# A change to a kernel

A Trainium2 kernel in raw Bass. Each change is traced through the code before it is run; then its result is given, and at the end why.

## The inputs

From the reference program:

~~~python
D_MODEL = 1024
BATCH = 1
SEQ = 512
DEPTH = 2
GRID_W = 64
CTX_LEN = 256
HEAD_DIM = 64
A_HEADS = 8
A_KV_HEADS = 2
A_GROUP = A_HEADS // A_KV_HEADS
A_BLOCK = 128
ROPE_THETA = 10000.0
B_HEADS = 8
NA_ROWS = 8
NA_COLS = 16
C_GROUPS = 4
C_GROUP_W = 128
BRANCH_W = 512
N_BRANCH = 3
D_FF = -(-8 * D_MODEL // (3 * 256)) * 256
IN_SIZES = (A_HEADS * HEAD_DIM, A_KV_HEADS * HEAD_DIM, A_KV_HEADS * HEAD_DIM,
            B_HEADS * HEAD_DIM, B_HEADS * HEAD_DIM, B_HEADS * HEAD_DIM,
            C_GROUPS * C_GROUP_W, N_BRANCH * D_MODEL)
IN_SPLITS = tuple(sum(IN_SIZES[:i + 1]) for i in range(len(IN_SIZES) - 1))
D_IN = sum(IN_SIZES)
DEEPNORM_ALPHA = (2.0 * DEPTH) ** 0.25
DEEPNORM_BETA = (8.0 * DEPTH) ** -0.25
LN_EPS = 1e-6
RMS_EPS = 1e-6
kernel_name = 'hybrid_gqa_natten_fnet_dit_block'
_drawn_inputs = setup_inputs
def setup_inputs(seed: int = 0) -> dict:
    key = jax.random.key(seed)
    ks = jax.random.split(key, 18)
    def nrm(k, shape, s):
        return jax.random.normal(k, shape, jnp.float32) * s
    D = D_MODEL
    return {
        'x': nrm(ks[0], (BATCH, SEQ, D), 1.0),
        'c': nrm(ks[1], (BATCH, D), 1.0),
        'ctx': nrm(ks[2], (BATCH, CTX_LEN, D), 1.0),
        'c_ctx': nrm(ks[3], (D,), 1.0),
        'w_ada': nrm(ks[4], (DEPTH, D, 6 * D), 0.5 * D ** -0.5),
        'b_ada': nrm(ks[5], (DEPTH, 6 * D), 0.02),
        'w_in': nrm(ks[6], (DEPTH, D, D_IN), D ** -0.5),
        'q_norm': 1.0 + nrm(ks[7], (DEPTH, HEAD_DIM), 0.02),
        'k_norm': 1.0 + nrm(ks[8], (DEPTH, HEAD_DIM), 0.02),
        'rpb': nrm(ks[9], (DEPTH, B_HEADS, 2 * NA_ROWS - 1, 2 * NA_COLS - 1), 0.2),
        'w_branch': nrm(ks[10], (DEPTH, N_BRANCH, BRANCH_W, D), BRANCH_W ** -0.5),
        'w_out': nrm(ks[11], (DEPTH, D, D), D ** -0.5 * DEEPNORM_BETA),
        'ln1_g': 1.0 + nrm(ks[12], (DEPTH, D), 0.02),
        'ln1_b': nrm(ks[13], (DEPTH, D), 0.02),
        'w_gu': nrm(ks[14], (DEPTH, D, 2 * D_FF), D ** -0.5),
        'w_down': nrm(ks[15], (DEPTH, D_FF, D), D_FF ** -0.5 * DEEPNORM_BETA),
        'ln2_g': 1.0 + nrm(ks[16], (DEPTH, D), 0.02),
        'ln2_b': nrm(ks[17], (DEPTH, D), 0.02),
    }
def setup_inputs(seed=0):
    import zlib
    import numpy as np
    out = dict(_drawn_inputs(seed))
    spreads = {}
    factors = {'ctx': 7.433,
     'c_ctx': 3.058,
     'b_ada': 5.739,
     'q_norm': 27.648,
     'k_norm': 26.454,
     'rpb': 24.152}
    for name, (base, spread) in spreads.items():
        noise = np.random.default_rng([zlib.crc32(name.encode()), seed]).standard_normal(out[name].shape)
        drawn = base * np.exp(spread * noise) if base else spread * noise
        out[name] = __import__('jax').numpy.asarray(drawn.astype(out[name].dtype))
    for name, factor in factors.items():
        out[name] = (out[name] * factor).astype(out[name].dtype)
    return out
~~~

## The kernel

This version passes the check below. Parts that the changes do not touch are left out, as marked.

~~~python
import concourse.bass as bass
from concourse import mybir
import math
import numpy as np
F32 = mybir.dt.float32
F32R = mybir.dt.float32r
I32 = mybir.dt.int32
ALU = mybir.AluOpType
ACT = mybir.ActivationFunctionType
AX = mybir.AxisListType
DEPTH = 2
D = 1024
LAT, CTX = 512, 256
P = 128
KD = D // P
LT, CT = LAT // P, CTX // P
ALLT = LT + CT
TOK = LAT + CTX
HALF = TOK // 2
HD = 64
# ... lines 21 to 25 left out
D_FF = 2816
FF = D_FF // P
UNIT = 8
HALF_UNIT = UNIT * P // 2
PARTS = ((0, 8), (8, 6), (14, 8))
# ... lines 31 to 42 left out
ADA_UNITS = 6 * D // P
ADA_SLOTS = 3
ORDER = (((0, 1), (3, 2), (4, 5)), ((0, 1), (2, 3), (4, 5)))
FILLS = 8
KEY_COPIES = 2 * 16
FILL_STEPS = 3 * KD
# ... lines 49 to 57 left out
MERGE_B_UNITS = (1, 2, 0, 3, 4, 5, 6, 7, 8, 9)
# ... lines 59 to 69 stand in the diff
FIRST_COLS = 5
FIRST_BY_ACT = (0, 3)
FIRST_STEPS = 12
FIRST_EVACS = KB + KB // 2
# ... lines 74 to 79 stand in the diff
ROPE_STEPS = ROTATE_STEPS + 3 + 2 * ALLT
# ... lines 81 to 83 left out
    def __init__(self, kind, layer, tiles, unit, units, part=None):
        self.kind, self.layer, self.tiles, self.unit, self.units, self.part = kind, layer, tiles, unit, units, part
        self.width = tiles * P
        self.first, self.chunks = 0, 0
        self.groups = ()
        self.at = {}
def plan():
    phases, unit = [], 0
    def add(kind, layer, tiles, units=0, part=None):
# ... lines 93 to 98 left out
    def add_part(name, layer, part, lead=0):
        first, chunks = PARTS[part]
# ... lines 101 to 115 left out
    for layer in range(DEPTH):
# ... lines 117 to 135 left out
    for ph in phases:
        ph.at = dict(counts)
# ... lines 138 to 144 left out
def linear_unit(ph, n):
# ... lines 146 to 151 stand in the diff
    return 3 * g + i if len(ph.groups[0]) < 4 else ph.groups[g][i]
# ... lines 153 to 162 left out
def increments(ph):
# ... lines 164 to 170 left out
        last, n = ends(ph), len(ph.groups)
# ... lines 172 to 201 left out
    if k == "attention":
        pairs = t // 2
        n, turns = HEADS * pairs, len(turn_order(ph))
        return {"part_folded": 2 * HEADS * ph.part, "scored": 2 * n, "max_part": 2 * n, "max_ready": 2 * n, "probs": 2 * n, "inverse": 2 * n, "p_ready": 2 * n,
# ... lines 206 to 211 stand in the diff
    if k == "down":
        return {"summed": KD}
    raise ValueError(k)
def build(nc, x_in, ctx_in, cond, cond_cols, w_first, w_ada, b_ada, stream, qk_gain, norm_rows, bias, ident_in,
          rope_in, dft_ch, dft_lat, dft_ctx, scratch, cond_scratch, out):
    phases, n_units = plan()
    base = (nc.sbuf_base + 63) // 64 * 64
    end = nc.sbuf_top
    cursor = [base]
    def sb(name, shape, dtype=F32, at=None):
        size = (2 if dtype == mybir.dt.bfloat16 else 4) * int(np.prod(shape[1:]))
        if at is None:
            at = cursor[0]
            cursor[0] += (size + 63) // 64 * 64
        assert at + size <= end, (name, at + size - end)
        return nc.alloc_sbuf_tensor_at(name, shape, dtype, offset=at)
    K = 1024
    raw = sb("raw", [P, 2, UNIT * P])
    w_hi = sb("w_hi", [P, 2, UNIT * P], F32R)
    w_lo = sb("w_lo", [P, 2, UNIT * P], F32R)
    h_hi = sb("h_hi", [P, KD, TOK], F32R)
    H_LO = cursor[0]
    h_lo_at = cursor[0]
    h_lo = sb("h_lo", [P, KD, TOK], F32R)
    ACC = cursor[0]
# ... lines 237 to 239 left out
    mods = sb("mods", [P, DEPTH * ADA_UNITS, 2])
    mods_v = mods[:, :, :].rearrange("p (l s k) c -> p l s k c", l=DEPTH, s=6)
    ada_bias = sb("ada_bias", [P, DEPTH * ADA_UNITS])
# ... lines 243 to 258 left out
    R = cursor[0]
# ... lines 260 to 297 left out
    xr = sb("xr", [P, ALLT, D], at=R + 72 * K)
    hid_hi = sb("hid_hi", [P, 8, TOK], F32R, at=R + 24 * K)
# ... lines 300 to 309 stand in the diff
    first_cond = sb("first_cond", [P, 2, D], at=R + 64 * K)
    first_ada = sb("first_ada", [P, 2 * (KD - FIRST_COLS), D], at=ACC)
# ... lines 312 to 314 left out
    ps = nc.alloc_psum_tensor("ps", [P, 8, 512], F32)
    def span(bank, width, start=0):
        n = (start + width + 511) // 512
        return ps[:, bank:bank + n, :].rearrange("p a b -> p (a b)")[:, start:start + width]
    def pair_out(c, part, run):
        first, _, count = run
        return o_sb[:, c, part, QUERY_START * first:QUERY_START * (first + count)]
    def pair_sum(branch, j, run):
        _, first, count = run
# ... lines 324 to 327 left out
    def product(bank, width, rows=slice(0, P)):
        return ps[rows, bank:bank + 2, 0:HALF] if width > LAT else ps[rows, bank, 0:width]
    def halves(cols, width):
        return cols.rearrange("p (a b) -> p a b", b=HALF) if width > LAT else cols
# ... lines 332 to 345 left out
    def S(name):
        if name not in sems:
            sems[name] = nc.alloc_semaphore(name)
        return sems[name]
    raw_ready = [[nc.alloc_semaphore(f"raw_ready{s}{half}") for half in range(2)] for s in range(2)]
# ... lines 351 to 355 left out
    def after(ph, n=1):
        return phases[phases.index(ph) + n]
    PRIMED = ("gated", "branch_read", "merged", "projected", "silu", "hidden", "summed", "added",
              "evacuated", "ada_used")
    def at(ph, name):
        return ph.at.get(name, 0) + (PRIME if name in PRIMED else 0)
    def wait(eng, name, count):
        if count > 0:
            eng.wait_ge(S(name), count)
# ... lines 365 to 370 stand in the diff
    block = nc.Block()
    with block:
        @block.sync
# ... lines 374 to 380 stand in the diff
            def load_ada(kind, first, count):
                for u in range(first, first + count):
                    if u - ADA_SLOTS >= ADA_FIRST:
                        sp.wait_ge(S("ada_used"), PRIME - ADA_FIRST + u - ADA_SLOTS + 1)
# ... lines 385 to 395 left out
            def load_rows(ph, u):
                step = u - ph.unit
                if step == 3:
                    sp.wait_ge(S("merged"), at(ph, "merged"))
                    if at(ph, "shifted"):
# ... lines 401 to 407 stand in the diff
                for g, first in enumerate((4, 10)):
                    i = step - first
                    if 0 <= i < len(ph.groups[g]):
# ... lines 411 to 438 stand in the diff
            def load_first(k):
                sp.dma_start(first_raw[k][:, :, :].rearrange("p a b -> p (a b)"), w_first[k, :, :]).then_inc(first_ready[k], 16)
# ... lines 441 to 446 left out
            for t in range(ALLT):
                src = x_in[t * P:(t + 1) * P, :] if t < LT else ctx_in[(t - LT) * P:(t - LT + 1) * P, :]
# ... lines 449 to 458 left out
            for u in range(n_units):
# ... lines 460 to 466 stand in the diff
                if u >= 2:
# ... lines 468 to 474 stand in the diff
                    nc.gpsimd.tensor_tensor(w_lo[:, u % 2, cols], raw[:, u % 2, cols], w_hi[:, u % 2, cols].bitcast(F32),
                                            ALU.subtract).then_inc(S("lo_made"), 1)
# ... lines 477 to 527 left out
        def _(act):
# ... lines 529 to 537 left out
            def split(u, s):
                for half in range(2):
# ... lines 540 to 545 stand in the diff
                if use:
                    use()
                if not isinstance(u, int) or u + 2 < n_units:
                    split(u + 2, s)
# ... lines 550 to 727 left out
            def piece(ph, what, h, part):
# ... lines 729 to 731 left out
                for x in range(2):
                    rows = slice(HD * x, HD * x + HD)
                    if what == "q":
                        dst, src = q_st[0][h][x][rows, a:b], ps[rows, turn_bank(ph, order), 0:b - a]
                    else:
                        dst, src = k_hh[0][rows, h, a:b], ps[HD * h:HD * h + HD, turn_bank(ph, order), 0:b - a]
                    last = nc.scalar.activation(dst, src, ACT.Copy)
                last.then_inc(S("hi_out"), 1)
            def merge_c(ph):
                nxt = after(ph)
                for n in range(12):
                    c = 2 * (n // 3) + n % 3
                    def use():
                        act.wait_ge(S("merged"), at(ph, "merged") + c - 3)
# ... lines 746 to 753 stand in the diff
            def merge_a(ph):
# ... lines 755 to 895 left out
            def bridge(ph):
# ... lines 897 to 985 left out
                else:
# ... lines 987 to 992 left out
                    applied(ph, 1)
# ... lines 994 to 1000 stand in the diff
                            act.wait_ge(S("hidden"), at(ph, "hidden") + 2 * i + c - 1)
                            nc.scalar.activation(halves(silu_g[:, c, 0:ph.width], ph.width), product(chunk_bank(ph, c), ph.width), ACT.Silu
                                                 ).then_inc(S("silu"), 1)
# ... lines 1004 to 1009 stand in the diff
            for ph in phases:
                {"first_norm": first_norm, "modulate": modulate, "fourier_in": fourier_in, "tokens_a": tokens_a,
# ... lines 1012 to 1014 left out
        def _(dve):
            prime(dve, ("branch_read", "merged", "hidden", "summed", "added", "ada_used"))
# ... lines 1017 to 1023 stand in the diff
                            dve.wait_ge(S("ada_half"), u + 1 - ADA_FIRST)
                        nc.vector.scalar_tensor_tensor(
                            ada_unused[kind][:, :], ada_raw[kind][:, u % ADA_SLOTS, :], 1.0, ada_cond[kind][:, c, :],
                            ALU.mult, ALU.mult, accum_out=mods[:, u:u + 1, c]).then_inc(S(done), 1)
            def ada_three(kind, n):
# ... lines 1029 to 1036 stand in the diff
                count = [start]
                def step(*instructions):
                    for instruction in instructions:
                        count[0] += 1
                        instruction.then_inc(S(name), 1)
                    dve.wait_ge(S(name), count[0])
                return step
# ... lines 1044 to 1145 left out
                    nc.vector.tensor_copy(h_hi[:, k, a:b], turned_columns(ph, k, 0, b - a)).then_inc(S("h_hi"), 1)
# ... lines 1147 to 1205 left out
                        nc.vector.tensor_copy(h_hi[:, k, a:b], some).then_inc(S("h_hi"), 1)
                        dve.wait_ge(S("h_hi"), at(ph, "h_hi") + n)
                        nc.vector.tensor_tensor(h_lo[:, k, a:b], some, h_hi[:, k, a:b].bitcast(F32), ALU.subtract).then_inc(S("h_lo"), 1)
# ... lines 1209 to 1214 left out
            def heads_view(ph, a, t):
# ... lines 1216 to 1227 stand in the diff
                sums = var_s[:, :].rearrange("p (t h) -> p t h", t=ALLT)
                step(nc.vector.memset(var_s[:, :], 1.0))
                dve.wait_ge(S("rope_loaded"), 16 * (ph.layer + 1))
                for n, (g, scale) in enumerate(((0, QSCALE), (1, QSCALE), (2, 1.0), (3, 1.0))):
                    last = nc.vector.scalar_tensor_tensor(
                        rope_g[:, n, :, :], rope[:, n % 2, :, :], scale,
                        gain[:, ph.layer, g, :].unsqueeze(1).broadcast_to([P, ALLT, HD]), ALU.mult, ALU.mult)
                step(last)
# ... lines 1236 to 1241 stand in the diff
                    sq, _ = heads_view(ph, rope_t[t % 2][:, :], t)
# ... lines 1243 to 1248 left out
            def piece(ph, what, h, part):
# ... lines 1250 to 1252 left out
                for x in range(2):
                    rows, other = slice(HD * x, HD * x + HD), slice(HD * (1 - x), HD * (2 - x))
# ... lines 1255 to 1282 left out
                            def of(v, q):
                                return v.rearrange("p h (a q d) -> p h a q d", a=2, q=2)[:, :, :, q, :]
# ... lines 1285 to 1312 left out
            def merge_c(ph):
                w = ph.width
                def pair(chunk, c):
# ... lines 1316 to 1318 left out
                        dve.wait_ge(S("unit_done"), ph.unit + 3 * (c // 2) + 3)
# ... lines 1320 to 1340 stand in the diff
                nc.vector.tensor_tensor(halves(gate, w), halves(gate, w), product(bank, w), ALU.mult).then_inc(S("branch_read"), 1)
# ... lines 1342 to 1516 left out
            def chunk_of_hidden(ph, n, c, count, a, b, bank, wide, gate=silu_g):
                w = b - a
                hi = hid_hi[:, bass.ds(n, 1), a:b].rearrange("p a b -> p (a b)")
                lo = hid_lo[:, bass.ds(n, 1), a:b].rearrange("p a b -> p (a b)")
                up = product(bank, w) if wide else ps[:, bank, 0:w]
                def shaped(x):
                    return halves(x, w) if wide else x
                dve.wait_ge(S("silu"), at(ph, "silu") + count + 1)
                nc.vector.tensor_tensor(up, shaped(gate[:, c % 2, 0:w]), up, ALU.mult).then_inc(S("hidden"), 1)
                dve.wait_ge(S("hidden"), at(ph, "hidden") + count + 1)
                nc.vector.tensor_copy(shaped(hi), up).then_inc(S("hidden_hi"), 1)
                dve.wait_ge(S("hidden_hi"), at(ph, "hidden_hi") + count + 1)
                nc.vector.tensor_tensor(shaped(lo), up, shaped(hi.bitcast(F32)), ALU.subtract).then_inc(S("hidden_lo"), 1)
# ... lines 1530 to 1536 left out
            def bridge(ph):
# ... lines 1538 to 1603 left out
                affine(ph, 1)
# ... lines 1605 to 1643 stand in the diff
                    with dve.Fori(0, KD // DOWN_BANKS) as i:
                        several(i, False)
# ... lines 1646 to 1653 left out
        def _(pe):
# ... lines 1655 to 2102 left out
            def bridge(ph):
# ... lines 2104 to 2110 left out
                        pe.wait_ge(S("hidden_lo"), at(ph, "hidden_lo") - k_tiles + k + 1)
                def late_ready(k):
                    if k >= k_tiles - LATE:
                        pe.wait_ge(S("hidden_lo"), at(ph, "hidden_lo") + k - k_tiles + LATE + 1)
# ... lines 2115 to 2165 left out
                for g, tiles in enumerate(ph.groups):
                    a, b = columns_of(tiles)
                    for c in range(LEAD):
# ... lines 2169 to 2179 left out
                        else:
                            pe.wait_ge(S("silu"), at(ph, "silu") + n)
# ... lines 2182 to 2188 stand in the diff
                        u, bank, wide = ph.unit + 4 * i + 2 * c, chunk_bank(ph, c), ph.width > LAT
                        if c:
                            pe.wait_ge(S("summed"), at(ph, "summed") - 1)
# ... lines 2192 to 2194 left out
                        columns(ph, u, 0, fixed(bank, wide), h_hi, h_lo, KD).then_inc(S("unit_done"), 1)
                        pe.wait_ge(S("summed"), at(ph, "summed") - 2 + 2 * c)
                        pe.wait_ge(S("hidden_lo"), at(ph, "hidden_lo") + 2 * i + c - 1)
# ... lines 2198 to 2203 stand in the diff
                    for s in range(DOWN_BANKS):
                        pe.wait_ge(S("summed"), at(ph, "summed") + DOWN_BANKS * i + s - DOWN_BANKS + 1)
                        columns(ph, ph.unit + DOWN_BANKS * i + s, s % 2, fixed(2 * s, ph.width > LAT), hid_hi, hid_lo, chunks,
                                ready=ready).then_inc(S("unit_done"), 1)
            for ph in phases:
                work = {"first_norm": first_norm, "modulate": modulate, "fourier_in": fourier_in, "tokens_a": tokens_a,
                        "fourier": fourier, "merge_c": merge_c, "merge_a": merge_a, "merge_b": merge_b, "values": values,
                        "attention": attention, "bridge": bridge, "gate_up": gate_up, "down": down}.get(ph.kind)
# ... lines 2212 to 2222 stand in the diff
    return (0, 2)[key] if c == 0 else 6
# ... lines 2224 to 2248 left out
        first, end = max(a, x), min(b, y)
# ... lines 2250 to 2263 left out
    for c, first in ((1, 2 * pairs - 3), (2, 4 * pairs - 3), (3, 4 * pairs)):
        for part in range(pairs - 1):
# ... lines 2266 to 2288 left out
    return sum(len(fill_passes(ph, n)) for n in range(f))
# ... lines 2290 to 2292 left out
    f, part = divmod(n + 2, ph.tiles // 2)
    steps = FILL_STEPS * len(fill_passes(ph, f))
    return f, range(steps * part // (ph.tiles // 2), steps * (part + 1) // (ph.tiles // 2)) if f < FILLS else range(0)
def first_pass_ended(ph, n, late):
    f, part = divmod(n + 2, ph.tiles // 2)
# ... lines 2298 to 2302 left out
    f, rest = divmod(n + 3, pairs)
# ... lines 2304 to 2306 left out
    tiles = [row * GRID_W + block * WIN + col for block in range(GRID_W // WIN)]
    for block in (2, 3):
        half, mirror = P // 2, LAT - tiles[3 - block]
        tiles[block] = np.concatenate([tiles[block][:ROWS], mirror[half + ROWS:], mirror[ROWS:half + ROWS]])
    return np.concatenate(tiles)
def context_order():
    first = np.arange(P)
# ... lines 2314 to 2321 left out
    units = []
# ... lines 2323 to 2346 left out
        gate, up = feature_units(w_gu[l][:, :D_FF]), feature_units(w_gu[l][:, D_FF:])
# ... lines 2348 to 2350 left out
        for n, (first, count) in enumerate(PARTS):
# ... lines 2352 to 2364 left out
    queries, tiles = np.roll(np.arange(LAT), -QUERY_START).reshape(LT, P), np.arange(LAT).reshape(LT, P)
# ... lines 2366 to 2372 left out
        at = 2 * P * t
# ... lines 2374 to 2383 left out
    for half, where in enumerate((pos // GRID_W, pos % GRID_W)):
# ... lines 2385 to 2419 left out
def program(nc, arrays):
    args = [nc.dram_tensor(f"in_{n}", a.shape, mybir.dt.from_np(a.dtype), kind="ExternalInput").ap()
            for n, a in arrays.items()]
    scratch = nc.dram_tensor("scratch", (2 * DEPTH, ALLT, P, D), F32, kind="Internal").ap()
# ... lines 2424 to 2437 left out
~~~

## The check

Each version is built for the chip and then run in the instruction-level simulator with its race detector on. The run must end, and the outputs must be finite and agree with the reference within bounds. A version can fail by a data race, a semaphore race, a deadlock, NaN or inf, wrong values, a read of memory that it has not written, or a refusal by the build. The simulator fills memory that was never written with NaN and refuses most reads of bytes that still belong to an earlier tile. The race detector takes semaphore waits and drains, with what follows from them, as order. Queue order serves between TensorE's matmuls and transposes, except in the row-tile case below; on another engine it does not order a compute instruction's write after an earlier compute instruction's read, whatever the distance. It also counts as data races, when nothing orders them, two engines on one PSUM bank and 32-partition quadrant, reads included; two matmuls from different row tiles of one tiling mode into one bank and quadrant; and two Pool instructions in which different Q7 cores both read or both write the same 16 partitions, the cores being counted from each operand's start partition. A wait on an engine's compute instruction covers its earlier compute instructions. Most reads of SBUF or PSUM bytes last written under another tensor's name are refused, padding included.

## Change 1, to the kernel above

~~~diff
--- before.py
+++ after.py
@@ -59,11 +59,13 @@
 VALUE_BANKS = (4, 5, 6, 7, 2, 3)
 VALUE_ORDER = (2, 3, 4, 5, 0, 1)
 PRIME = 8
-ADA_WINDOWS = {"tokens_a": (16, 32), "merge_c": (32, 48)}
-ADA_LOADS = {"tokens_a": {2: 3, 3: 3, 4: 3, 5: 3, 6: 3, 7: 1}, "merge_c": {3: 3, 7: 2, 8: 3, 9: 2, 10: 3, 11: 3}}
-ADA_AFTER_PAIR = (4, 6, 6, 0)
-ADA_BESIDE = {("gate_up", 0): (48, 4), ("down", 0): (60, 4), ("gate_up", 1): (72, 3), ("down", 1): (81, 4),
-              ("gate_up", 2): (93, 1)}
+ADA_WINDOWS = {("tokens_a", 0): (16, 32), ("merge_c", 0): (32, 48), ("tokens_a", 1): (66, 81), ("merge_c", 1): (81, 96)}
+ADA_LOADS = {("tokens_a", 0): {2: 3, 3: 3, 4: 3, 5: 3, 6: 3, 7: 1}, ("merge_c", 0): {3: 3, 7: 2, 8: 3, 9: 2, 10: 3, 11: 3},
+             ("tokens_a", 1): {2: 3, 3: 3, 4: 3, 5: 3, 6: 3}, ("merge_c", 1): {3: 3, 7: 2, 8: 3, 9: 2, 10: 3, 11: 2}}
+ADA_AFTER_PAIR = ((4, 6, 6, 0), (4, 6, 5, 0))
+ADA_BOTH = 64
+ADA_BESIDE = {("gate_up", 0): (48, 4), ("down", 0): (60, 2)}
+ADA_BESIDE_END = 66
 ADA_PER_PAIR = 6
 ADA_FIRST = 2 * KD
 FIRST_AHEAD = 3
@@ -74,6 +76,12 @@
 GROUPS = {(0, 0): ((0, 1, 2), (3, 4, 5)), (0, 1): ((0, 1, 2, 3), (4, 5)),
           (1, 0): ((0, 1), (2, 3)), (1, 1): ((0, 1), (2, 3))}
 ALL_TILES = (tuple(range(ALLT)),)
+SEVEN = 7
+FACTOR_BANK = (0, 1, 3, 2, 0, 2, 1)
+FACTOR_BEGINS = (True, True, True, True, False, False, False)
+SUMMED_FACTOR = {1: 1, 3: 2, 2: 3, 6: 4}
+CROSSED = {1: 0, 2: 1, 3: 2, 5: 3}
+CROSS_STEPS = 10
 FIRST_ROOT, SECOND_ROOT = 14, 16
 ROOT_BANK = 3
 ROTATE_STEPS = 11 + 3 * ALLT
@@ -146,6 +154,13 @@
     return 2 * KD + 2 * late_chunks(ph) + n
 def last_rows(ph, g):
     return ph.kind == "bridge" and ph.part == 1 and ph.layer == DEPTH - 1 and g == len(ph.groups) - 1
+def sevenfold(ph):
+    return ph.kind == "gate_up" and ph.tiles == ALLT and ph.part > 0
+def factor_slot(ph, j):
+    rest = -SEVEN * ph.chunks % 4
+    return (j + sum(j >= 2 * SEVEN * (x + 1) for x in range(rest))) % 4
+def factor_held(ph, j):
+    return max(x for x in range(j) if factor_slot(ph, x) == factor_slot(ph, j))
 def ada_beside(ph):
     return ADA_BESIDE.get((ph.kind, ph.part)) if ph.layer == 0 and ph.tiles == ALLT and ph.kind in ("gate_up", "down") else None
 def slot_of(ph, g, i):
@@ -206,6 +221,10 @@
                 "turned_p": turns, "hi_out": turns, "lo_out": turns, "attended": n, "moved": n, "folded": n,
                 "o_hi": KB * pairs, "o_lo": KB * pairs, "fill_out": passes_to(ph, FILLS), "k_dup": 3 * ph.part * KEY_COPIES,
                 "fill_lo": passes_to(ph, 6) * ph.part, "fill_half": passes_to(ph, FILLS) - FILLS}
+    if sevenfold(ph):
+        n = ph.chunks
+        return {"silu": n, "hidden": n, "hidden_hi": n, "hidden_lo": n, "factor_done": 5 * n, "factor_hi": 3 * n, "factor_lo": 3 * n,
+                "factor_summed": 4 * n, "first_out": n, "combined": 5 * n}
     if k == "gate_up":
         n = ph.chunks
         return {"silu": n, "hidden": n, "hidden_hi": n, "hidden_lo": n}
@@ -300,10 +319,16 @@
     hid_lo = sb("hid_lo", [P, 8, TOK], F32R, at=R + 48 * K)
     silu_g = sb("silu_g", [P, 2, TOK], at=R)
     silu_late = sb("silu_late", [P, 2, CTX], at=h_lo_at)
-    ada_at = {"tokens_a": ACC, "merge_c": R + 69 * K, "gate_up": R + 72 * K}
-    ada_raw = {k: sb(f"ada_raw_{k}", [P, ADA_SLOTS, D], at=a) for k, a in ada_at.items()}
-    ada_cond = {k: sb(f"ada_cond_{k}", [P, 2, D], at=a + 12 * K) for k, a in ada_at.items()}
-    ada_unused = {k: sb(f"ada_unused_{k}", [P, D], mybir.dt.bfloat16, at=a + 20 * K) for k, a in ada_at.items()}
+    ada_at = {"tokens_a": (ACC, ACC + 12 * K, ACC + 20 * K), "merge_c": (R + 69 * K, R + 81 * K, R + 89 * K),
+              "gate_up": (R + 6 * K, R + 96 * K, R + 18 * K)}
+    ada_raw = {k: sb(f"ada_raw_{k}", [P, ADA_SLOTS, D], at=a) for k, (a, _, _) in ada_at.items()}
+    ada_cond = {k: sb(f"ada_cond_{k}", [P, 2, D], at=a) for k, (_, a, _) in ada_at.items()}
+    ada_unused = {k: sb(f"ada_unused_{k}", [P, D], mybir.dt.bfloat16, at=a) for k, (_, _, a) in ada_at.items()}
+    crossed_hi = [sb(f"crossed_hi{x}", [P, KD // 2, HALF], F32R, at=R + (6, 12, 18, 96)[x] * K) for x in range(4)]
+    crossed_lo = [sb(f"crossed_lo{x}", [P, KD // 2, HALF], F32R, at=R + (72 + 6 * x) * K) for x in range(4)]
+    crossed = [sb(f"crossed{x}", [P, KD // 2, HALF], at=R + (72 + 6 * x) * K) for x in range(4)]
+    factor_sum = sb("factor_sum", [P, HALF_UNIT], at=R + 102 * K)
+    silu_seven, pair_u2, pair_p1 = silu_g[:, 0:1, :], silu_g[:, 1, 0:HALF], silu_g[:, 1, HALF:TOK]
     first_at = (R, R + 8 * K, R + 16 * K, R + 48 * K, R + 56 * K)
     first_raw = [sb(f"first_raw{k}", [P, KD, 2 * P], at=a) for k, a in enumerate(first_at)]
     first_rows = sb("first_rows", [2, FIRST_COLS, 2 * P], at=H_LO + 6 * 4 * TOK)
@@ -365,6 +390,34 @@
     def prime(eng, names):
         for name in names:
             eng.sem_inc(S(name), PRIME)
+    def factor_of(ph, j):
+        n, i = divmod(j, SEVEN)
+        slots = raw[:, 0, 0:HALF_UNIT], raw[:, 0, HALF_UNIT:], raw[:, 1, 0:HALF_UNIT], raw[:, 1, HALF_UNIT:]
+        return (slots[0], factor_sum[:, :], slots[0], slots[2], slots[1], slots[3], factor_sum[:, :])[i]
+    def half_slot(w, q):
+        return w[:, q // 2, HALF_UNIT * (q % 2):HALF_UNIT * (q % 2 + 1)]
+    def factor_count(ph, j, names, before, early):
+        n, i = divmod(j, SEVEN)
+        few, many = names
+        if early:
+            return (few, at(ph, few) + 3 * n + i + 1) if i < 3 else (many, before + 4 * n + i - 2)
+        if i in (3, 6):
+            return many, before + 2 * n + i // 3
+        return few, at(ph, few) + 5 * n + (i + 1 if i < 3 else i)
+    def factor_done(ph, j):
+        return factor_count(ph, j, ("factor_done", "unit_done"), ph.unit, False)
+    def factor_hi(ph, j):
+        return factor_count(ph, j, ("factor_hi", "hi_made"), 2 * ph.unit, True)
+    def factor_lo(ph, j):
+        return factor_count(ph, j, ("factor_lo", "lo_made"), 2 * ph.unit, True)
+    def wait_for(eng, name_and_count):
+        name, count = name_and_count
+        eng.wait_ge(S(name), count)
+    def seven_of(u):
+        for ph in phases:
+            if sevenfold(ph) and ph.unit <= u < ph.unit + ph.units:
+                return ph
+        return None
     TERMS = ("lo_hi", "hi_lo", "hi_hi")
     def term(name, slot, x_hi, x_lo):
         return {"lo_hi": (w_lo, x_hi), "hi_lo": (w_hi, x_lo), "hi_hi": (w_hi, x_hi)}[name]
@@ -374,7 +427,13 @@
         def _(sp):
             def load_unit(u):
                 for half in range(2):
-                    if u >= 2:
+                    held = seven_of(u - 2)
+                    if held:
+                        n, up = divmod(u - 2 - held.unit, 2)
+                        wait_for(sp, factor_lo(held, SEVEN * n + ((2, 4), (3, 5))[up][half]))
+                        if not up:
+                            sp.wait_ge(S("factor_summed"), at(held, "factor_summed") + 4 * n + 4)
+                    elif u >= 2:
                         sp.wait_ge(S("lo_made"), 2 * (u - 2) + half + 1)
                     sp.dma_start(raw[:, u % 2, HALF_UNIT * half:HALF_UNIT * (half + 1)],
                                  stream[u, :, HALF_UNIT * half:HALF_UNIT * (half + 1)]).then_inc(raw_ready[u % 2][half], 16)
@@ -401,7 +460,7 @@
                         sp.wait_ge(S("shifted"), at(ph, "shifted"))
                         sp.wait_ge(S("stored"), at(ph, "stored"))
                     if ph.layer == 0 and ph.part == 1:
-                        sp.wait_ge(S("ada_used"), PRIME - ADA_FIRST + DEPTH * ADA_UNITS)
+                        sp.wait_ge(S("ada_used"), PRIME - ADA_FIRST + ADA_BESIDE_END)
                     for n in range(2):
                         sp.dma_start(ln_rows[:, n, :], norm_rows[ph.layer, ph.part, n, :].partition_broadcast(P)
                                      ).then_inc(S("rows_loaded"), 16)
@@ -411,28 +470,30 @@
                         t = ph.groups[g][i]
                         sp.dma_start(xr[:, t, :], rows_of(ph, t)).then_inc(S(f"x_loaded{g}"), 16)
             def window(ph, u):
-                loads = ADA_LOADS[ph.kind]
+                loads = ADA_LOADS[ph.kind, ph.layer]
                 step = u - ph.unit
                 if step not in loads:
                     return
                 if step == min(loads):
                     if ph.kind == "tokens_a":
                         sp.wait_ge(S("first_mods"), KD)
+                        if ph.layer:
+                            sp.wait_ge(S("rows_turned"), at(ph, "rows_turned"))
                     else:
                         sp.wait_ge(S("mixed"), at(ph, "mixed"))
                     load_cond(ph.kind)
-                n = ADA_WINDOWS[ph.kind][0] + sum(count for other, count in loads.items() if other < step)
+                n = ADA_WINDOWS[ph.kind, ph.layer][0] + sum(count for other, count in loads.items() if other < step)
                 load_ada(ph.kind, n, loads[step])
             def beside(ph, u):
                 first, count = ada_beside(ph)
-                each = 4 if ph.kind == "gate_up" and ph.part else 2
-                n, rest = divmod(u - ph.unit - 2, each)
+                n, rest = divmod(u - ph.unit - 2, 2)
                 if rest or n not in range(count):
                     return
                 if first == ADA_UNITS and n == 0:
                     sp.wait_ge(S("normed"), at(ph, "normed"))
                     sp.wait_ge(S("normed_odd"), at(ph, "normed_odd"))
                     sp.wait_ge(S("stored"), at(ph, "stored"))
+                    sp.wait_ge(S("turned"), at(ph, "turned"))
                     load_cond("gate_up")
                 load_ada("gate_up", first + ADA_SLOTS * n, ADA_SLOTS)
             sp.dma_start(cond_act[:, :, :], cond_cols[:, :, :]).then_inc(S("cond_loaded"), 16)
@@ -460,7 +521,7 @@
                 for ph in phases:
                     if ph.kind == "bridge":
                         load_rows(ph, u)
-                    elif ph.kind in ADA_WINDOWS and ph.layer == 0:
+                    elif (ph.kind, ph.layer) in ADA_WINDOWS:
                         window(ph, u)
                     elif ada_beside(ph):
                         beside(ph, u)
@@ -468,7 +529,18 @@
                     load_unit(u)
         @block.gpsimd
         def _(pool):
+            def factor_lows(ph, n):
+                for j in range(SEVEN * n, SEVEN * n + SEVEN):
+                    slot, src = factor_slot(ph, j), factor_of(ph, j)
+                    wait_for(pool, factor_hi(ph, j))
+                    nc.gpsimd.tensor_tensor(half_slot(w_lo, slot), src, half_slot(w_hi, slot).bitcast(F32),
+                                            ALU.subtract).then_inc(S(factor_lo(ph, j)[0]), 1)
             def lo_part(u):
+                seven = seven_of(u)
+                if seven:
+                    if (u - seven.unit) % 2 == 0:
+                        factor_lows(seven, (u - seven.unit) // 2)
+                    return
                 for half in range(2):
                     cols = slice(HALF_UNIT * half, HALF_UNIT * (half + 1))
                     pool.wait_ge(S("hi_made"), 2 * u + half + 1)
@@ -540,6 +612,18 @@
                     cols = slice(HALF_UNIT * half, HALF_UNIT * (half + 1))
                     act.wait_ge(raw_ready[s][half], 8 * (u - s) + 16)
                     nc.scalar.activation(w_hi[:, s, cols], raw[:, s, cols], ACT.Copy).then_inc(S("hi_made"), 1)
+            def factor_split(ph, j):
+                n, i = divmod(j, SEVEN)
+                slot, u = factor_slot(ph, j), ph.unit + 2 * n
+                if i in SUMMED_FACTOR:
+                    act.wait_ge(S("factor_summed"), at(ph, "factor_summed") + 4 * n + SUMMED_FACTOR[i])
+                elif i == 0:
+                    act.wait_ge(raw_ready[0][0], 8 * u + 16)
+                elif i == 4:
+                    act.wait_ge(raw_ready[0][1], 8 * u + 16)
+                else:
+                    act.wait_ge(raw_ready[1][1], 8 * u + 16)
+                nc.scalar.activation(half_slot(w_hi, slot), factor_of(ph, j), ACT.Copy).then_inc(S(factor_hi(ph, j)[0]), 1)
             warmed = [0]
             def unit_done(u, s, use=None):
                 act.wait_ge(S("unit_done"), u + 1)
@@ -746,8 +830,7 @@
                         nc.scalar.activation(halves(gate_c[:, c % 4, 0:ph.width], ph.width), product(2 * (c % 2), ph.width), ACT.Sigmoid
                                              ).then_inc(S("gated"), 1)
                     if n == 11:
-                        if not ph.layer:
-                            act.wait_ge(S("ada_used"), PRIME - ADA_FIRST + ADA_WINDOWS[ph.kind][1])
+                        act.wait_ge(S("ada_used"), PRIME - ADA_FIRST + ADA_WINDOWS[ph.kind, ph.layer][1])
                         for name in start_pieces(nxt):
                             piece(nxt, *name)
                     unit_done(ph.unit + n, n % 2, use if n % 3 < 2 else None)
@@ -994,7 +1077,38 @@
                     store(ph, 1)
                 if ends(ph):
                     act.wait_ge(S("stored"), at(ph, "stored") + 16 * (ph.tiles + 1))
+            def seven_products(ph):
+                last = SEVEN * ph.chunks
+                for j in range(last):
+                    n, i = divmod(j, SEVEN)
+                    bank = seven_bank(n)
+                    wait_for(act, factor_done(ph, j))
+                    if i == 0:
+                        if n:
+                            act.wait_ge(S("combined"), at(ph, "combined") + 5 * n - 2)
+                        nc.scalar.activation(pair_p1, ps[:, bank, 0:HALF], ACT.Copy).then_inc(S("first_out"), 1)
+                    if j + 4 < last:
+                        wait_for(act, factor_done(ph, factor_held(ph, j + 4)))
+                        factor_split(ph, j + 4)
+                    else:
+                        slot, half = divmod(j + 4 - last, 2)
+                        act.wait_ge(raw_ready[slot][half], 8 * (ph.unit + ph.units) + 16)
+                        nc.scalar.activation(half_slot(w_hi, 2 * slot + half), half_slot(raw, 2 * slot + half), ACT.Copy).then_inc(S("hi_made"), 1)
+                    if i == 6:
+                        act.wait_ge(S("combined"), at(ph, "combined") + 5 * n + 5)
+                        act.wait_ge(S("hidden"), at(ph, "hidden") + n)
+                        nc.scalar.activation(halves(silu_seven[:, 0, :], TOK), product(bank, TOK), ACT.Silu).then_inc(S("silu"), 1)
+            def crossed_his(ph):
+                act.wait_ge(S("crossed"), CROSS_STEPS)
+                act.wait_ge(S("ada_used"), PRIME - ADA_FIRST + ADA_BESIDE_END)
+                for x in range(4):
+                    nc.scalar.activation(crossed_hi[x][:, :, :], crossed[x][:, :, :], ACT.Copy).then_inc(S("crossed_hi"), 1)
             def gate_up(ph):
+                if sevenfold(ph):
+                    seven_products(ph)
+                    return
+                if sevenfold(after(ph, -1)):
+                    act.wait_ge(S("hidden"), at(ph, "hidden"))
                 with act.Fori(0, ph.chunks // 2) as i:
                     for c in range(2):
                         def use():
@@ -1004,6 +1118,18 @@
                         unit_done(ph.unit + 4 * i + 2 * c, 0, use)
                         unit_done(ph.unit + 4 * i + 2 * c + 1, 1)
             def down(ph):
+                nxt = after(ph)
+                if sevenfold(nxt):
+                    for n in range(KD):
+                        if n < KD - 2:
+                            unit_done(ph.unit + n, n % 2)
+                        else:
+                            act.wait_ge(S("unit_done"), ph.unit + n + 1)
+                            for j in range(2):
+                                factor_split(nxt, 2 * (n - KD + 2) + j)
+                        if n == KD - 4 and ph.part == 0:
+                            crossed_his(ph)
+                    return
                 with act.Fori(0, KD // 2) as i:
                     for s in range(2):
                         unit_done(ph.unit + 2 * i + s, s)
@@ -1017,7 +1143,7 @@
             def ada_units(kind, first, end):
                 for u in range(first, end):
                     dve.wait_ge(ada_ready[u % ADA_SLOTS], 16 * ((u - ADA_FIRST) // ADA_SLOTS) + 16)
-                    for c, done in enumerate(("ada_half", "ada_used")):
+                    for c, done in enumerate(("ada_half", "ada_used")) if u < ADA_BOTH else ((0, "ada_used"),):
                         if c == 0:
                             dve.wait_ge(S("ada_used"), PRIME + u - ADA_FIRST)
                         else:
@@ -1029,8 +1155,9 @@
                 ada_units(kind, ADA_SLOTS * n, ADA_SLOTS * n + ADA_SLOTS)
             def ada_biased(first, end, count):
                 dve.wait_ge(S("ada_used"), PRIME - ADA_FIRST + end)
-                nc.vector.tensor_tensor(mods[:, first:end, :], mods[:, first:end, :],
-                                        ada_bias[:, first:end].unsqueeze(2).broadcast_to([P, end - first, 2]), ALU.add
+                n = 2 if first < ADA_BOTH else 1
+                nc.vector.tensor_tensor(mods[:, first:end, 0:n], mods[:, first:end, 0:n],
+                                        ada_bias[:, first:end].unsqueeze(2).broadcast_to([P, end - first, n]), ALU.add
                                         ).then_inc(S("mods_ready"), 1)
                 dve.wait_ge(S("mods_ready"), count)
             def chain(name, start):
@@ -1216,12 +1343,12 @@
                 n = NH_A if t < ph.tiles else KV_A
                 return a[:, (NH_A - n) * HD:].rearrange("p (h d) -> p h d", d=HD), n
             def tokens_a(ph):
+                first, end = ADA_WINDOWS[ph.kind, ph.layer]
                 if ph.layer:
                     parts_of_h(after(ph, -1), 1)
                     dve.wait_ge(S("stored"), at(ph, "stored"))
                 else:
                     dve.wait_ge(S("cond_loaded"), 16 * 3)
-                    first, end = ADA_WINDOWS[ph.kind]
                     ada_units(ph.kind, first, first + 4)
                     dve.wait_ge(S("gain_loaded"), 16)
                 step = chain("rope_step", at(ph, "rope_step"))
@@ -1236,6 +1363,9 @@
                 if not ph.layer:
                     ada_units(ph.kind, first + 4, end)
                     ada_biased(first, end, 1)
+                else:
+                    dve.wait_ge(S("cond_loaded"), 16 * 6)
+                    ada_units(ph.kind, first, end)
                 dve.wait_ge(S("evacuated"), at(ph, "evacuated") + ph.tiles + ALLT)
                 for t in range(ALLT):
                     x, n = heads_view(ph, tok_a[:, t, :], t)
@@ -1320,21 +1450,22 @@
                     dve.wait_ge(S("gated"), at(ph, "gated") + c + 1)
                     nc.vector.tensor_tensor(halves(chunk, w), halves(gate_c[:, c % 4, 0:w], w), product(4 + 2 * (c % 2), w), ALU.mult
                                             ).then_inc(S("merged"), 1)
-                if not ph.layer:
-                    dve.wait_ge(S("cond_loaded"), 16 * 4)
-                    n, end = ADA_WINDOWS[ph.kind]
+                dve.wait_ge(S("cond_loaded"), 16 * (7 if ph.layer else 4))
+                n, end = ADA_WINDOWS[ph.kind, ph.layer]
                 for c in range(KD):
                     if c == KD - 2:
                         for name in start_pieces(after(ph)):
                             piece(after(ph), *name)
                     pair(acc[:, c, 0:w], c)
-                    if c % 2 and not ph.layer:
-                        ada_units(ph.kind, n, n + ADA_AFTER_PAIR[c // 2])
-                        n += ADA_AFTER_PAIR[c // 2]
+                    if c % 2:
+                        ada_units(ph.kind, n, n + ADA_AFTER_PAIR[ph.layer][c // 2])
+                        n += ADA_AFTER_PAIR[ph.layer][c // 2]
                     if c == 1 and ROTATED_FIRST[ph.layer] < ALLT:
                         rotate(ph, ROTATED_FIRST[ph.layer], ALLT)
-                if not ph.layer:
-                    ada_biased(ADA_WINDOWS[ph.kind][0], end, 2)
+                if ph.layer:
+                    ada_biased(ADA_BOTH, end, MODS_READY[1, 1])
+                else:
+                    ada_biased(ADA_WINDOWS[ph.kind, 0][0], end, MODS_READY[0, 1])
             def gate_chunk(ph, c, gate, bank):
                 w = ph.width
                 dve.wait_ge(S("gated"), at(ph, "gated") + c + 1)
@@ -1605,39 +1736,109 @@
                 if not ends(ph):
                     roots(ph, 1, 1)
                     applied(ph, 1)
+            def first_sums_of(ph, n):
+                u, made = ph.unit + 2 * n, at(ph, "factor_summed") + 4 * n
+                g0, u0, u1 = factor_of(ph, 0), factor_of(ph, 3), factor_of(ph, 5)
+                dve.wait_ge(raw_ready[1][0], 8 * u + 16)
+                dve.wait_ge(raw_ready[1][1], 8 * u + 16)
+                if n:
+                    wait_for(dve, factor_lo(ph, SEVEN * n - 1))
+                nc.vector.tensor_tensor(factor_sum[:, :], u0, u1, ALU.add).then_inc(S("factor_summed"), 1)
+                dve.wait_ge(raw_ready[0][0], 8 * u + 16)
+                nc.vector.tensor_tensor(u0, g0, u0, ALU.subtract).then_inc(S("factor_summed"), 1)
+                wait_for(dve, factor_lo(ph, SEVEN * n))
+                dve.wait_ge(S("factor_summed"), made + 2)
+                nc.vector.tensor_tensor(g0, u1, u0, ALU.subtract).then_inc(S("factor_summed"), 1)
+            def last_sum_of(ph, n):
+                u, made = ph.unit + 2 * n, at(ph, "factor_summed") + 4 * n
+                dve.wait_ge(raw_ready[0][1], 8 * u + 16)
+                wait_for(dve, factor_lo(ph, SEVEN * n + 1))
+                dve.wait_ge(S("factor_summed"), made + 3)
+                nc.vector.tensor_tensor(factor_sum[:, :], factor_of(ph, 4), factor_of(ph, 2), ALU.subtract).then_inc(S("factor_summed"), 1)
+            def seven_products(ph):
+                for n in range(ph.chunks):
+                    a, c, d, b = (ps[:, seven_bank(n) + x, 0:HALF] for x in range(4))
+                    made = at(ph, "combined") + 5 * n
+                    last_sum_of(ph, n)
+                    dve.wait_ge(S("first_out"), at(ph, "first_out") + n + 1)
+                    wait_for(dve, factor_done(ph, SEVEN * n + 2))
+                    nc.vector.tensor_tensor(pair_u2, b, pair_p1, ALU.add).then_inc(S("combined"), 1)
+                    wait_for(dve, factor_done(ph, SEVEN * n + 3))
+                    dve.wait_ge(S("combined"), made + 1)
+                    nc.vector.tensor_tensor(pair_p1, d, pair_u2, ALU.add).then_inc(S("combined"), 1)
+                    dve.wait_ge(S("combined"), made + 2)
+                    nc.vector.tensor_tensor(b, c, pair_p1, ALU.add).then_inc(S("combined"), 1)
+                    if n + 1 < ph.chunks:
+                        first_sums_of(ph, n + 1)
+                    wait_for(dve, factor_done(ph, SEVEN * n + 5))
+                    nc.vector.tensor_tensor(d, d, pair_u2, ALU.add).then_inc(S("combined"), 1)
+                    wait_for(dve, factor_done(ph, SEVEN * n + 6))
+                    nc.vector.tensor_tensor(c, c, pair_u2, ALU.add).then_inc(S("combined"), 1)
+                    chunk_of_hidden(ph, n, 0, n, 0, TOK, seven_bank(n) + 2, True, silu_seven)
+            def crossing(ph):
+                step = chain("crossed", 0)
+                hi, lo = ({(r, t): x[:, 4 * r:4 * r + 4, HALF * t:HALF * t + HALF].bitcast(F32) for r in range(2) for t in range(2)}
+                          for x in (h_hi, h_lo))
+                t1, t2, t3, t4 = (x[:, :, :] for x in crossed)
+                def of(dst, a, b, op):
+                    return lambda: step(nc.vector.tensor_tensor(dst, a, b, op))
+                return [of(t1, hi[0, 1], hi[0, 0], ALU.subtract), of(t4, lo[0, 1], lo[0, 0], ALU.subtract), of(t1, t1, t4, ALU.add),
+                        of(t2, hi[1, 1], t1, ALU.subtract), of(t2, t2, lo[1, 1], ALU.add),
+                        of(t3, hi[1, 1], hi[0, 1], ALU.subtract), of(t4, lo[1, 1], lo[0, 1], ALU.subtract), of(t3, t3, t4, ALU.add),
+                        of(t4, hi[1, 0], t2, ALU.subtract), of(t4, t4, lo[1, 0], ALU.add)]
+            def crossed_rest(x):
+                dve.wait_ge(S("crossed_hi"), x + 1)
+                nc.vector.tensor_tensor(crossed_lo[x][:, :, :], crossed[x][:, :, :], crossed_hi[x][:, :, :].bitcast(F32),
+                                        ALU.subtract).then_inc(S("crossed_lo"), 1)
             def gate_up(ph):
+                if sevenfold(ph):
+                    seven_products(ph)
+                    return
                 w = ph.width
                 beside = ada_beside(ph)
                 if beside and beside[0] == ADA_UNITS:
-                    dve.wait_ge(S("cond_loaded"), 32 + 16 * (len(ADA_WINDOWS) + 1))
+                    dve.wait_ge(S("cond_loaded"), 16 * 5)
                 def pair(i, ada):
                     for c in range(2):
                         n = 2 * i + c
-                        if ada and not ph.part:
+                        if ada:
                             ada_three("gate_up", beside[0] // ADA_SLOTS + n)
-                        elif ada and c:
-                            ada_three("gate_up", beside[0] // ADA_SLOTS + i)
                         dve.wait_ge(S("unit_done"), ph.unit + 4 * i + 2 * c + 2)
                         chunk_of_hidden(ph, ph.first + n, c, n, 0, w, chunk_bank(ph, c) + 2, w > LAT)
-                loaded = beside[1] // (1 if ph.part else 2) if beside else 0
+                loaded = beside[1] // 2 if beside else 0
                 for i in range(loaded):
                     pair(i, True)
-                if (ph.kind, ph.part) == list(ADA_BESIDE)[-1] and beside:
-                    ada_biased(ADA_UNITS, DEPTH * ADA_UNITS, MODS_READY[1, 0])
                 if loaded < ph.chunks // 2:
                     with dve.Fori(loaded, ph.chunks // 2) as i:
                         pair(i, False)
             def down(ph):
                 beside, w = ada_beside(ph), ph.width
-                def several(i, ada):
+                def several(i, unrolled):
                     for s in range(DOWN_BANKS):
                         n = DOWN_BANKS * i + s
-                        if s % 2 and ada:
+                        if unrolled and s % 2 and beside and n // 2 < beside[1]:
                             ada_three("gate_up", (beside[0] + ADA_SLOTS * (n // 2)) // ADA_SLOTS)
                         dve.wait_ge(S("unit_done"), ph.unit + n + 1)
                         summed(ph, n, [(acc[:, bass.ds(n, 1), a:b].rearrange("p a b -> p (a b)"), stretch(2 * s, a, b, w),
                                         mods_v[:, ph.layer, 5, bass.ds(n, 1), c]) for a, b, c in stretches(w)])
-                if beside:
+                        if unrolled:
+                            beside_down(n)
+                nxt = after(ph)
+                steps = []
+                if sevenfold(nxt) and ph.part == 0:
+                    dve.wait_ge(S("stored"), at(ph, "stored"))
+                    dve.wait_ge(S("normed"), at(ph, "normed"))
+                    steps = crossing(ph)
+                def beside_down(n):
+                    for step in steps[2 * n:2 * n + 2]:
+                        step()
+                    if n == KD - 3 and steps:
+                        ada_biased(ADA_UNITS, ADA_BOTH, MODS_READY[1, 0])
+                        for x in range(4):
+                            crossed_rest(x)
+                    if n == KD - 2:
+                        first_sums_of(nxt, 0)
+                if sevenfold(nxt):
                     for i in range(KD // DOWN_BANKS):
                         several(i, True)
                 else:
@@ -2182,7 +2383,40 @@
                         group_columns(u + 1, 1, lead_bank(g, 2 * c + 1), h_hi, h_lo, KD, a, b,
                                       between=turn_columns(ph, 1) if g == 0 and c == LEAD - 1 else lambda k: None
                                       ).then_inc(S("unit_done"), 1)
+            def seven_products(ph):
+                for j in range(SEVEN * ph.chunks):
+                    n, i = divmod(j, SEVEN)
+                    bank = seven_bank(n) + FACTOR_BANK[i]
+                    if i == 0:
+                        if n < 2:
+                            pe.wait_ge(S("summed"), at(ph, "summed") - 2 + 2 * n)
+                        else:
+                            pe.wait_ge(S("silu"), at(ph, "silu") + n - 1)
+                    elif i == 2 and n > 1:
+                        pe.wait_ge(S("hidden_lo"), at(ph, "hidden_lo") + n - 1)
+                    elif i == 4:
+                        pe.wait_ge(S("first_out"), at(ph, "first_out") + n + 1)
+                    elif i > 4:
+                        pe.wait_ge(S("combined"), at(ph, "combined") + 5 * n + i - 3)
+                    if i in CROSSED:
+                        x_hi, x_lo, first, a = crossed_hi[CROSSED[i]], crossed_lo[CROSSED[i]], 0, 0
+                        if n == 0 and ph.part == 1:
+                            pe.wait_ge(S("crossed_lo"), CROSSED[i] + 1)
+                    else:
+                        x_hi, x_lo, first, a = h_hi, h_lo, KD // 2 * (i > 0), HALF * (i == 6)
+                    wait_for(pe, factor_lo(ph, j))
+                    slot = factor_slot(ph, j)
+                    for k in range(KD // 2):
+                        for name in TERMS:
+                            w, x = term(name, 0, x_hi, x_lo)
+                            last = nc.tensor.matmul(ps[:, bank, 0:HALF], half_slot(w, slot)[:, k * P:(k + 1) * P], x[:, first + k, a:a + HALF],
+                                                    start=FACTOR_BEGINS[i] and k == 0 and name == TERMS[0],
+                                                    stop=k == KD // 2 - 1 and name == TERMS[-1], skip_group_check=True)
+                    last.then_inc(S(factor_done(ph, j)[0]), 1)
             def gate_up(ph):
+                if sevenfold(ph):
+                    seven_products(ph)
+                    return
                 pe.wait_ge(S("summed"), at(ph, "summed") - DOWN_BANKS + 1)
                 with pe.Fori(0, ph.chunks // 2) as i:
                     for c in range(2):
@@ -2198,6 +2432,8 @@
                         columns(ph, u + 1, 1, fixed(bank + 2, wide), h_hi, h_lo, KD).then_inc(S("unit_done"), 1)
             def down(ph):
                 chunks = PARTS[ph.part][1]
+                if sevenfold(after(ph, -1)):
+                    pe.wait_ge(S("hidden_lo"), at(ph, "hidden_lo") - 1)
                 def ready(k):
                     pe.wait_ge(S("hidden_lo"), at(ph, "hidden_lo") - chunks + k + 1)
                 with pe.Fori(0, KD // DOWN_BANKS) as i:
@@ -2212,11 +2448,13 @@
                 if work:
                     work(ph)
 TOKEN_BANKS = ((6, 7, 0, 1, 2, 3, 4, 5), (1, 2, 0, 3, 4, 5, 6, 7))
-MODS_READY = {(0, 1): 2, (1, 0): 3, (1, 1): 3}
+MODS_READY = {(0, 1): 2, (1, 0): 3, (1, 1): 4}
 def token_banks(ph):
     return [TOKEN_BANKS[ph.layer][n % 8] for n in range(ph.tiles + ALLT)]
 def chunk_bank(ph, c):
     return 4 * ((c + (ph.part == 0)) % 2)
+def seven_bank(n):
+    return 4 * (n % 2)
 def lead_bank(g, n):
     return (2 * KD + 2 * LEAD * g + n) % PRODUCT_BANKS
 def qk_bank(c, key):
~~~

### Trace

1. Hunks in diff order.
   - Constants: ada windows keyed by (kind, layer), `ADA_BOTH = 64`, `ADA_BESIDE_END = 66`, tables for seven products, `CROSS_STEPS = 10`.
   - Helpers `sevenfold`, `factor_slot`, `factor_held`.
   - Increment counts: `factor_done` 5n, `factor_hi` and `factor_lo` 3n, `factor_summed` 4n, `first_out` n, `combined` 5n.
   - SBUF: ada buffers move; `crossed_hi` at R+6, 12, 18, 96 K; `crossed` and `crossed_lo` at R+72 to R+96 K; `factor_sum` at R+102 K; `pair_u2` and `pair_p1` in `silu_g[:, 1]`.
   - SP: `load_unit` waits on `factor_lo` and `factor_summed`; ada loads extend to layer 1.
   - Pool: `factor_lows`. ACT: `factor_split`, `seven_products`, `crossed_his`. DVE: sums of weight halves, combinations, crossing. PE: seven products in banks `seven_bank(n)` to +3. `MODS_READY[1, 1]` becomes 4.

2. Algebra. With raw quarters g0, g1, u0, u1, the sums are S1 = u0+u1, S3 = g0-u0 (stored over u0), S2 = u1-S3 = u0+u1-g0 (stored over g0), S4 = g1-S2. The crossing gives T1 = h01-h00, T2 = h11-T1, T3 = h11-h01, and h10-T2. Products by i: g0·h00 in bank 0, S1·T1 in 1, S2·T2 in 3, S3·T3 in 2, g1·h10 added in 0, u1·(h10-T2) added in 2, S4·h11 added in 1. U2 = P6+P1. Bank 3 becomes P5+P7+U2, bank 2 becomes P7-P4+U2, bank 1 becomes P5+P3+U2. These are gate in banks 0 and 1 and up in banks 2 and 3, as `product(bank, TOK)` and `seven_bank(n) + 2` read them. The values close.

3. Accumulation. Do the bits in bank 0 and 2 survive until i = 4 and 5? `FACTOR_BEGINS` starts i = 0..3, each in its own bank, so no later start clears another group. The Trainium skill's PSUM page says the clear covers only the bank of the output. DVE writes bits neither way. Closed.

4. PSUM order within a chunk. ACT reads bank 0 after product 0; PE i=4 waits `first_out` n+1. `combined` 2 reads bank 2 and PE i=5 waits 5n+2. `combined` 3 reads bank 1 and PE i=6 waits 5n+3. ACT's silu waits 5n+5. Reuse at n=2: i=0 waits `silu` at+1, i=2 waits `hidden_lo` at+1. At n=0 and n=1 the `summed` waits of at-2 and at cover the banks of the preceding down. No collision found.

5. `pair_p1` and `pair_u2`. ACT at n=1 waits `combined` 3, the last reader of `pair_p1`. DVE's rewrite of `pair_u2` at n=1 follows its wait on `silu` for n=0, which ACT issued only after `combined` 5. Closed.

6. Weight slots. For 6 chunks, `rest` is 2: j=13 is slot 1, j=14 slot 3, j=17 slot 2, j=28 slot 2, and j=42 would be slot 0. At j=10 ACT splits 14 and waits product 11 (held in slot 3). Product 11 needs `first_out` of n=1, given at j=7, and its own low, whose high was made at j=7. At j=11 product 12 needs only `combined` 7; at j=12 product 13 needs `combined` 8. Neither needs a later ACT instruction. For 4 chunks `rest` is 0 and j=24..27 end in slots 0..3. The last four iterations refill slots 0..3 with the next two units. Closed.

7. Counts. Chunk n gives `hi_made` and `lo_made` four each (i = 3..6) and `unit_done` two (i = 3, 6). These match 2 and 1 per unit. `raw_ready` at 8u+16 matches both slots for even u.

8. Reload of raw. For a unit into slot 0 SP waits lows 2 and 4 and `factor_summed` 4n+4; for slot 1, lows 3 and 5 after that wait on the same queue. All readers of the four quarters are covered.

9. Crossing in down part 0. Two steps per n finish 10 at n=4. ACT waits `crossed` 10 after its unit 4 split, so units 5 and 6 already have their highs. Ada 60..65 are consumed at n=1 and n=3, so `ADA_BESIDE_END` is reached. `crossed_rest` at n=5 finds `crossed_hi` served. No cycle. `factor_sum` overlaps the tail of `ada_cond`, whose DVE reads are covered by the wait in `ada_biased` at n=5.

10. Weight sums on DVE, n=0, called at `n == KD - 2`. The lines:
    `nc.vector.tensor_tensor(factor_sum[:, :], u0, u1, ALU.add).then_inc(S("factor_summed"), 1)`
    `dve.wait_ge(raw_ready[0][0], 8 * u + 16)`
    `nc.vector.tensor_tensor(u0, g0, u0, ALU.subtract).then_inc(S("factor_summed"), 1)`
    The first reads u0 = `raw[:, 1, 0:512]`; the second writes those same 2 KiB. Is the write ordered after the first instruction's read? The only wait between is for the DMA of g0 into `raw[:, 0, 0:512]`. That DMA waits for earlier lows, never for this sum, so its arrival says nothing about sum 1. No wait for `factor_summed` made+1 stands there. On DVE, queue order does not order a write after an earlier read under this check. The pair is unordered.

11. Does something later in the function cover it? `dve.wait_ge(S("factor_summed"), made + 2)` stands after the second sum and orders only the third, which overwrites g0. `last_sum_of` waits made+3. So sums 3 and 4 have their waits and only sum 2 lacks one. For n=1 the wait before sum 1 is on `factor_lo(6)`, and again only `raw_ready[0][0]` stands before sum 2. The gap repeats in every chunk. The Trainium skill's VectorE page warns that the pipeline drain is no data-visibility fence for a read after a write; here the check's rule on a later write decides.

12. Other DVE pairs. In `crossing` each `step` waits for its own count. `combined` 2 waits made+1 before rewriting `pair_p1`; `combined` 5 rewrites bank 1 after product 6, which waited for `combined` 3. These close.

13. Ada in layer 1. For u ≥ 64 only c=0 runs and signals `ada_used` once, so counts stay one per unit. Windows sum: 15 loads to 81, then 15 to 96; pairs 4+6+5 = 15. `ada_biased(64, 96, 4)` uses one column. Closed on printed lines.

14. Weighing. Algebra, counts, slots and progress hold. One access pair is unordered on every schedule: sum 1's read of u0 and sum 2's write over it, first met near the end of down part 0 in layer 0. The forecast is a data race in SBUF.

Verdict before the run: it fails with a data race (chance of passing: 10 in 100).

### Result

The version passed the check. It also gave the right result on a Trainium2 chip.

## Why change 1 passed

A near version deadlocked:

~~~text
DeadlockException: Deadlock detected!
simulate(): machine quiescent with 54 timeline(s) still parked — deadlock:
  core 0 I-18445: parked on SemWait { wait: SyncWait { sync_type: semaphore, id: 128, ant_name: Some("lo_made"), wait_mode: sem_ge_reg, wait_value: None, wait_reg: Some("PE_tmp_18442") }, receive_overhead_ns: 29 }
  co
~~~

From that version to this one:

~~~diff
--- before.py
+++ after.py
@@ -1798,5 +1798,5 @@
                 beside = ada_beside(ph)
                 if beside and beside[0] == ADA_UNITS:
-                    dve.wait_ge(S("cond_loaded"), 32 + 16 * (len(ADA_WINDOWS) + 1))
+                    dve.wait_ge(S("cond_loaded"), 16 * 5)
                 def pair(i, ada):
                     for c in range(2):
~~~

The easiest place to break is the `cond_loaded` count. `ADA_WINDOWS` grows from two keys to four. The old wait, `32 + 16 * (len(ADA_WINDOWS) + 1)`, gave 80; with four keys it would ask for 112.

By the printed waits, the counts run 48 in layer 0 `tokens_a`, 64 in its `merge_c`, 80 for `load_cond("gate_up")`, then `16 * 6` and `16 * 7` in the layer 1 windows. When layer 0 `gate_up` starts, only 80 can have arrived. `dve.wait_ge(S("cond_loaded"), 16 * 5)` asks for exactly that.

The near version keeps the old expression. DVE would stop before its first hidden chunk, waiting for loads that SP reaches only in layer 1. SP then waits on `ada_used` before its next weight load, so ACT waits on `raw_ready`, makes no further `w_hi`, and Pool's `lo_made` stops. The message shows a PE register wait parked on `lo_made`, likely the loop of that `gate_up`; it does not print the DVE wait. The deciding rule comes from the code: a wait must not ask for an increment issued only after work behind it.

The trace in hindsight. Step 10 went wrong. It took the write over `u0` in `nc.vector.tensor_tensor(u0, g0, u0, ALU.subtract)` after sum 1's read as a certain race, from the check's rule on a write after an earlier read. Its reading of the waits is right: only `raw_ready[0][0]` stands between, and it does not signal sum 1. Yet the run reported no race. What orders or excuses the pair is not settled by the code or the message. Step 14 rested its forecast of a data race, and the verdict, on this pair alone, so both were false.

For the chip, the Trainium skill's VectorE page says that the next operation does not start until the pipe empties, but adds that one which is not held starts earlier. Its data-visibility warning concerns a read after a write; step 11 cited it as that and rested on the check's rule instead. The chip run gave the right result.

Step 13 closed the ada windows on sums and column counts and never counted `cond_loaded`. `len(ADA_WINDOWS)` changing from 2 to 4, beside the waits `16 * 6` and `16 * 7`, showed that risk before the run.

To carry over. When a change adds keys to a table, recompute every semaphore count derived from its length against the loads issued by that point. On DVE, a write over an earlier instruction's input and a read of its output are different hazards; this one pass does not show that the first may go without a wait in general.
